# A change to a kernel

A Trainium2 kernel in raw Bass. Each change is traced through the code before it is run; then its result is given, and at the end why.

## The inputs

From the reference program:

~~~python
D_MODEL = 1024
BATCH = 1
SEQ = 256
DEPTH = 1
CHUNK = 64
CONV_WIDTH = 1024
CONV_K = 3
SSM_WIDTH = 512
SSM_GROUP = 16
SSM_GROUPS = SSM_WIDTH // SSM_GROUP
SSM_STATE = 64
DT_MIN = 1e-3
DT_MAX = 1e-1
N_BRANCHES = 2
IN_COLS = 3 * CONV_WIDTH + SSM_WIDTH + N_BRANCHES * D_MODEL
N_EXPERT_GROUPS = 4
EXPERTS_PER_GROUP = 8
N_EXPERTS = N_EXPERT_GROUPS * EXPERTS_PER_GROUP
EXPERT_FF = 512
TOP_K_INNER = 2
EPS = 1e-6
kernel_name = "hybrid_conv_s5_hiermoe_block"
_drawn_inputs = setup_inputs
def setup_inputs(seed: int = 0) -> dict:
    key = jax.random.key(seed)
    ks = jax.random.split(key, 24)
    f32 = jnp.float32
    nrm = lambda k, shape, scale: jax.random.normal(k, shape, f32) * scale
    L_, D = DEPTH, D_MODEL
    G, N, H = SSM_GROUPS, SSM_STATE, SSM_GROUP
    return {
        "x": nrm(ks[0], (BATCH, SEQ, D), 1.0),
        "norm_mix": 1.0 + nrm(ks[1], (L_, D), 0.01),
        "w_in": nrm(ks[2], (L_, D, IN_COLS), D ** -0.5),
        "conv_w": nrm(ks[3], (L_, CONV_K, 1, CONV_WIDTH), CONV_K ** -0.5),
        "conv_b": nrm(ks[4], (L_, CONV_WIDTH), 0.01),
        "w_conv_out": nrm(ks[5], (L_, CONV_WIDTH, D), CONV_WIDTH ** -0.5),
        "ssm_a_re": -0.5 + nrm(ks[6], (L_, G, N), 0.01),
        "ssm_a_im": jnp.pi * jnp.arange(N, dtype=f32)[None, None, :] + nrm(ks[7], (L_, G, N), 0.01),
        "ssm_log_dt": jax.random.uniform(ks[8], (L_, G), f32, math.log(DT_MIN), math.log(DT_MAX)),
        "ssm_b_re": nrm(ks[9], (L_, G, N, H), (2 * H) ** -0.5),
        "ssm_b_im": nrm(ks[10], (L_, G, N, H), (2 * H) ** -0.5),
        "ssm_c_re": nrm(ks[11], (L_, G, H, N), (2 * N) ** -0.5),
        "ssm_c_im": nrm(ks[12], (L_, G, H, N), (2 * N) ** -0.5),
        "ssm_d": nrm(ks[13], (L_, SSM_WIDTH), 1.0),
        "w_glu_a": nrm(ks[14], (L_, SSM_WIDTH, D), SSM_WIDTH ** -0.5),
        "w_glu_b": nrm(ks[15], (L_, SSM_WIDTH, D), SSM_WIDTH ** -0.5),
        "gate_bias": nrm(ks[16], (L_, N_BRANCHES, D), 0.01),
        "w_o": nrm(ks[17], (L_, D, D), D ** -0.5),
        "norm_ffn": 1.0 + nrm(ks[18], (L_, D), 0.01),
        "w_route_group": nrm(ks[19], (L_, D, N_EXPERT_GROUPS), D ** -0.5),
        "b_route_group": nrm(ks[20], (L_, N_EXPERT_GROUPS), 0.01),
        "w_route_expert": nrm(ks[21], (L_, D, N_EXPERTS), D ** -0.5),
        "b_route_expert": nrm(ks[22], (L_, N_EXPERTS), 0.01),
        "w_gate": nrm(jax.random.fold_in(ks[23], 0), (L_, N_EXPERTS, D, EXPERT_FF), D ** -0.5),
        "w_up": nrm(jax.random.fold_in(ks[23], 1), (L_, N_EXPERTS, D, EXPERT_FF), D ** -0.5),
        "w_down": nrm(jax.random.fold_in(ks[23], 2), (L_, N_EXPERTS, EXPERT_FF, D), EXPERT_FF ** -0.5),
        "norm_final": 1.0 + nrm(jax.random.fold_in(ks[23], 3), (D,), 0.01),
    }
def setup_inputs(seed=0):
    import zlib
    import numpy as np
    out = dict(_drawn_inputs(seed))
    spreads = {}
    factors = {'conv_b': 3.541,
     'ssm_a_re': 64.0,
     'ssm_log_dt': 16.452,
     'ssm_b_re': 25.32,
     'ssm_b_im': 17.075,
     'ssm_c_im': 12.059,
     'gate_bias': 8.0,
     'norm_ffn': 2.712,
     'b_route_group': 3.612,
     'b_route_expert': 8.0,
     'norm_final': 34.49,
     'ssm_a_im': 4.196,
     'ssm_c_re': 8.0}
    for name, (base, spread) in spreads.items():
        noise = np.random.default_rng([zlib.crc32(name.encode()), seed]).standard_normal(out[name].shape)
        drawn = base * np.exp(spread * noise) if base else spread * noise
        out[name] = __import__('jax').numpy.asarray(drawn.astype(out[name].dtype))
    for name, factor in factors.items():
        out[name] = (out[name] * factor).astype(out[name].dtype)
    return out
~~~

## The kernel

This version passes the check below. Parts that the changes do not touch are left out, as marked.

~~~python
from contextlib import ExitStack
import concourse.bass as bass
from concourse import mybir
D = 1024
T = 256
P = 128
KD = D // P
TB = T // P
SSM = 512
YB = SSM // P
GROUPS, STATE, GH = 32, 64, 16
ST = GROUPS * STATE // P
NEG, EG, NE = 4, 8, 32
FF = 512
KF = FF // P
EPS = 1e-6
UNIT = 4096
# ... lines 18 to 23 left out
PACK = P // SLOTS
PACKS = NE // PACK
# ... lines 26 to 38 left out
PI_HI, PI_MID = 6.28125, 0.0019350051879882812
PI_LO = TWO_PI - PI_HI - PI_MID
ROUNDER = 12582912.0
# ... lines 42 to 49 stand in the diff
def mixer_schedule():
    mains = []
    for j in range(KD):
# ... lines 53 to 64 left out
    for g, main in enumerate(mains):
# ... lines 66 to 70 left out
def block_kernel(nc, x_in, x_columns, columns, mix, s5_b, s5_c, norm_ffn, route_w, route_b, first, last_rows, last_halves,
# ... lines 72 to 80 left out
    with ctx:
        def sb(name, shape, dt=f32):
            return ctx.enter_context(nc.sbuf_tensor(name, shape, dt))
        def sem(name):
            return ctx.enter_context(nc.semaphore(name))
        ring = sb("ring", [P, RING, UNIT])
        cols = sb("cols", [P, N_COLS])
        ident = sb("ident", [P, P])
# ... lines 89 to 95 left out
        stat = sb("stat", [P, 12])
        halfneg = sb("halfneg", [P, 2])
        minus_one = sb("minus_one", [P, TB])
        wr = sb("wr", [P, KD, NEG + NE])
        br = sb("br", [P, NEG + NE])
# ... lines 101 to 120 left out
        hT = x_region(TB * D, KD, T)
        x_sb = x_region(0, TB, D)
# ... lines 123 to 132 left out
        h2_region = region("h2_region", TB * D)
        zb = h2_region(0, 2, ST, 2 * GH)
        zc = h2_region(D, 2, YB, 2, STATE)
        s_first = h2_region(0, 4, 2, T)
        h2 = h2_region(0, TB, KD, P)
        o_sb = h2_region(0, TB, D)
# ... lines 139 to 141 left out
        mixed = m_region(0, KD, T)
        z_region = region("z_region", KD * T)
        bld = z_region(0, 2, ST, GH)
        btmp = z_region(512, 4, ST, GH)
# ... lines 146 to 151 stand in the diff
        act_sb = z_region(1536, KF, P)
        uT = late_region(KD * T, YB, T)
        g_ffn = late_region(KD * T, D)
        yT = late_region(KD * T + D, YB, T)
        extra3 = late_region(0, UNIT)
        conv_region = region("conv_region", 8 * T + 8)
        xs = conv_region(0, 2, T)
        v_sb = conv_region(2 * T, 2, T + 2)
        ct = conv_region(4 * T + 4, 2, T)
        gate = conv_region(6 * T + 4, 2, T)
# ... lines 162 to 168 stand in the diff
        weight = conv_region(1792, TB, NE)
        rank = conv_region(1856, TB, NE)
        over_no = conv_region(1920, SLOTS)
# ... lines 172 to 181 left out
        bank = [ctx.enter_context(nc.psum_tensor(f"bank{i}", [P, 512], f32)) for i in range(8)]
        loaded = [sem(f"loaded{i}") for i in range(RING)]
        extra_in = [sem(f"extra_in{i}") for i in range(4)]
        units_used = sem("units_used")
# ... lines 186 to 190 left out
        route_in = sem("route_in")
        ffn_in = sem("ffn_in")
# ... lines 193 to 199 left out
        sumsq = sem("sumsq")
        meansq = sem("meansq")
# ... lines 202 to 206 left out
        square_psum = sem("square_psum")
        diag_ready = sem("diag_ready")
        row_psum = sem("row_psum")
# ... lines 210 to 217 stand in the diff
        rho_ready = sem("rho_ready")
        angle_ready = sem("angle_ready")
        sines_ready = sem("sines_ready")
# ... lines 221 to 242 left out
        glu_psum = sem("glu_psum")
        glu_sig = sem("glu_sig")
# ... lines 245 to 256 stand in the diff
        weight_ready = sem("weight_ready")
        expin_ready = sem("expin_ready")
# ... lines 259 to 287 left out
        left_ready = sem("left_ready")
# ... lines 289 to 299 left out
        def mix_slot(u):
            return ring[:, u % MIX_RING, :]
# ... lines 302 to 304 left out
            return max(u for u in range(MIX_UNITS) if u % MIX_RING == slot)
        def mix_loaded(eng, u):
# ... lines 307 to 319 stand in the diff
        def gate_bank(what, n):
            return conv_bank(KD - 2) if what == "gb" and n + GATE_LAG >= KD else ACT_BANK
        def co_bank(n):
            return CO_BANKS[n % len(CO_BANKS)]
        def scaled_half(b, h):
            half = slice(512 * h, 512 * h + 512)
            return (h2[:, b, :, 64 * h:64 * h + 64].rearrange("p k q -> p q k"),
                    x_sb[:, b, half].rearrange("p (q k) -> p q k", k=KD),
                    g_ffn[:, half].rearrange("p (q k) -> p q k", k=KD))
        GATHER_PARTS, GATHER_BANKS = ((0, 1), (2, 3, 4), (5, 6, 7)), (4, 6, 7)
        def gathered(part):
            ks = GATHER_PARTS[part]
            return (xT[:, ks[0]:ks[-1] + 1, :],
                    bank[GATHER_BANKS[part]][:, 0:len(ks) * P].rearrange("p (k s) -> p k s", k=len(ks)))
# ... lines 334 to 338 left out
        def _(sp):
            sp.dma_start(cols[:], columns[:]).then_inc(cols_in, 16)
# ... lines 341 to 343 left out
            for c in range(U_PIECES):
                sp.dma_start(x_raw[:, 2 * c:2 * c + 2, :].rearrange("p k t -> p (k t)"), x_columns[c]).then_inc(x_cols_in[c], 16)
# ... lines 346 to 349 left out
            for u in range(1, MIX_UNITS):
                if u == 1:
                    sp.dma_start(bld.rearrange("p i t h -> p (i t h)"), s5_b[:]).then_inc(b_in, 16)
                    sp.dma_start(cld.rearrange("p i b n -> p (i b n)"), s5_c[:]).then_inc(c_in, 16)
                if u == 5:
                    sp.dma_start(wr.rearrange("p k n -> p (k n)"), route_w[:]).then_inc(route_in, 16)
                    sp.dma_start(br[:], route_b[:]).then_inc(route_in, 16)
                if u >= MIX_RING:
                    sp.wait_ge(units_used, u - MIX_RING + 1)
                sp.dma_start(mix_slot(u), mix[u]).then_inc(loaded[u % MIX_RING], 16)
# ... lines 360 to 362 left out
            def expert_source(pk, what, part):
                if what == "pair":
                    return first[part]
                if what == "rows":
                    return first[8 + part] if pk == 0 else last_rows[part]
# ... lines 368 to 371 left out
            def load_expert_unit(v):
                dst, landed = slots[slot_of(v)]
                src = expert_source(*UNITS[v])
                if v >= len(SLOT_ORDER):
                    sp.wait_ge(expert_units, v - len(SLOT_ORDER) + 1)
                elif slot_of(v) == RING + 2:
                    sp.wait_ge(residual_psum, 1)
# ... lines 379 to 386 stand in the diff
                    sp.wait_ge(units_used, last_mix_unit(slot_of(v)) + 1)
                sp.dma_start(dst[:, 0:src.shape[1]], src).then_inc(landed, 16)
            def over_load():
                with sp.Fori(1, ROUNDS) as rnd:
                    with sp.If(most_r > rnd * SLOTS):
                        with sp.Fori(0, PACKS) as it:
                            base = ((rnd - 1) * PACKS + it + 1) * PACK_UNITS
                            sp.wait_ge(over_units, base)
                            for w in range(PACK_UNITS):
                                e = w % PACK
                                view, landed = ((gate_v, over_gate), (up_v, over_up), (down_v, over_down))[w // PACK]
                                if w == 2 * PACK:
                                    sp.wait_ge(over_units, base + PACK)
                                sp.dma_start(slots[w % (2 * PACK)][0].rearrange("p (e n) -> p e n", e=1),
                                             view[:, bass.ds(it * PACK + e, 1), :]).then_inc(landed, 16)
            sp.wait_ge(s_ready, ST)
            sp.wait_ge(q_used, ST)
# ... lines 404 to 406 left out
            sp.wait_ge(most_ready, 1)
            most_r = sp.value_load(most[0:1, 0:1], min_val=0, max_val=T)
            with sp.If(most_r > SLOTS):
                sp.wait_ge(expert_units, before_last)
                over_load()
                sp.wait_ge(over_done, 1)
            for v in range(before_last, len(UNITS)):
                load_expert_unit(v)
            for b in range(TB):
                sp.wait_ge(out_dve, b + 1)
                sp.wait_ge(out_act, b + 1)
                sp.dma_start(out[0, b * P:(b + 1) * P, :], o_sb[:, b, :]).then_inc(stored, 16)
            sp.wait_ge(stored, 16 * TB)
        @block.gpsimd
        def _(pool):
# ... lines 422 to 434 left out
            nc.gpsimd.tensor_tensor(dt_t[:], eul[:], cols[:, R_LOGDT:R_LOGDT + ST], ALU.pow).then_inc(dt_ready, 1)
# ... lines 436 to 445 left out
            pool.wait_ge(meansq, 1)
            nc.gpsimd.tensor_tensor(stat[:, 4:6], stat[:, 2:4], halfneg[:], ALU.pow).then_inc(rstd, 1)
# ... lines 448 to 453 left out
            def state_sums(t):
                s, sp = state(t), sprod[:, t % 2]
                pool.wait_ge(q_ready, t + 1)
                nc.gpsimd.tensor_tensor(s[:, 0, :], s[:, 0, :], sp[:, 1, :], ALU.subtract)
                nc.gpsimd.tensor_tensor(s[:, 1, :], s[:, 1, :], sp[:, 0, :], ALU.add).then_inc(s_ready, 1)
            for t in range(ST):
                state_sums(t)
            def route_weights():
                pool.wait_ge(exp_ready, 2)
                link(nc.gpsimd.tensor_scalar(rs[:, 10, :], rs[:, 9, :], 1.0, None, ALU.add))
# ... lines 464 to 466 left out
                link(nc.gpsimd.tensor_tensor(rs[:, 14, :], rs[:, 13, :], rs[:, 9, :], ALU.mult))
                pool.wait_ge(member_ready, 1)
# ... lines 469 to 483 stand in the diff
            steps = [0]
            def link(ins):
# ... lines 486 to 489 left out
            for k in range(KD):
                if k % 2 == 0:
                    act.wait_ge(x_cols_in[k // 2], 16)
                nc.scalar.activation(h_raw[:, k, :], x_raw[:, k, :], ACT.Copy,
                                     scale=cols[:, R_GMIX + k:R_GMIX + k + 1]).then_inc(h_raw_ready, 1)
# ... lines 495 to 498 left out
            nc.scalar.activation(rstd_row, bank[0][:, 0:T], ACT.Copy).then_inc(row_ready, 1)
            act.wait_ge(bt_psum, 1)
            for i in range(2):
                ins = nc.scalar.activation(BT[:, :, i, :], bank[4 + i][:].rearrange("p (b n) -> p b n", b=YB), ACT.Copy)
            ins.then_inc(bt_ready, 1)
            def main(what, n):
                if what == "x":
# ... lines 506 to 508 left out
                    nc.scalar.activation(xs[:, n % 2, :], bank[ACT_BANK][:, 0:T], ACT.Copy).then_inc(xs_ready, 1)
                elif what == "ga":
                    act.wait_ge(ga_psum, n + 1)
                    nc.scalar.activation(mixed[:, n, :], bank[gate_bank("ga", n)][:, 0:T], ACT.Sigmoid,
                                         bias=cols[:, R_GATEB + n:R_GATEB + n + 1]).then_inc(ga_ready, 1)
                elif what == "gb":
                    act.wait_ge(gb_psum, n + 1)
                    nc.scalar.activation(gate_b[:, n, :], bank[gate_bank("gb", n)][:, 0:T], ACT.Sigmoid,
                                         bias=cols[:, R_GATEB + KD + n:R_GATEB + KD + n + 1]).then_inc(gb_ready, 1)
# ... lines 518 to 525 left out
            for b in range(TB):
                act.dma_start(x_sb[:, b, :], x_in[0, b * P:(b + 1) * P, :]).then_inc(x_in_s[b], 16)
            act.dma_start(g_ffn, norm_ffn.to_broadcast([P, D])).then_inc(ffn_in, 16)
            for n in range(KD):
                act.wait_ge(glu_psum, 2 * n + 1)
# ... lines 531 to 547 stand in the diff
                if n == 0:
                    ins = nc.scalar.activation(rt[:, :, 1, 0:NEG], rt[:, :, 0, 0:NEG], ACT.Exp)
                else:
                    ins = nc.scalar.activation(rs[:, 9, :], rs[:, 8, :], ACT.Exp)
                ins.then_inc(exp_ready, 1)
            def expert_pack(o, done, gate_used):
                for part in range(2):
                    if part == 1:
                        act.wait_ge(wselT_psum[o], done)
                        nc.scalar.activation(wselT, bank[5][:, 0:TB * P].rearrange("p (b t) -> p b t", b=TB),
                                             ACT.Copy).then_inc(wselT_ready[o], 1)
                    act.wait_ge(gather_psum[o], done * 3 - 2 + part)
                    nc.scalar.activation(*gathered(part), ACT.Copy).then_inc(xT_act[o], 1)
# ... lines 561 to 563 left out
                nc.scalar.activation(actT, bank[4][:].rearrange("p (c s) -> p c s", c=KF),
                                     ACT.Copy).then_inc(actT_ready[o], 1)
                act.wait_ge(down_psum[o], done * 2 - 1)
                nc.scalar.activation(y_sb[:, 0:512], bank[6][:], ACT.Copy).then_inc(y_act[o], 1)
# ... lines 568 to 575 left out
            for pk in range(PACKS - 1):
                expert_pack(0, pk + 1, gate_used(pk))
                if pk == 0:
                    act.dma_start(g_fin[0:1, :], norm_final.unsqueeze(0)).then_inc(fin_in, 16)
                if pk == 1:
                    for h in range(2):
                        act.wait_ge(fin_psum, h + 1)
                        nc.scalar.activation(g_fin[:, 512 * h:512 * h + 512], bank[4 + h][:], ACT.Copy).then_inc(fin_ready, 1)
# ... lines 584 to 590 left out
            def square(b, h):
                i = 2 * b + h
                nc.scalar.activation(junk[:, i], bank[i][:], ACT.Square, accum_out=stat[:, 6 + i:7 + i]).then_inc(sumsq, 1)
# ... lines 594 to 602 left out
            for b in range(TB):
                act.wait_ge(rstd, 3 + b)
                nc.scalar.activation(o_sb[:, b, 0:512], o_sb[:, b, 0:512], ACT.Copy, scale=stat[:, 4 + b:5 + b]).then_inc(out_act, 1)
        @block.vector
        def _(dve):
            steps = [0]
            def link(ins):
                steps[0] += 1
# ... lines 611 to 618 stand in the diff
                V.tensor_scalar(stat[:, 2 + b:3 + b], stat[:, 7 + 2 * b:8 + 2 * b], 1.0 / D, stat[:, b:b + 1],
                                ALU.mult, ALU.add).then_inc(meansq, 1)
            for piece in range(U_PIECES):
# ... lines 622 to 624 left out
                if piece >= 1:
                    dve.wait_ge(square_step, 2 * piece)
                    V.tensor_tensor(square_sum, squares[:, 0] if piece == 1 else square_sum, squares[:, piece], ALU.add)\
# ... lines 628 to 630 left out
            are, aim = cols[:, R_ARE:R_ARE + ST], cols[:, R_AIM:R_AIM + ST]
# ... lines 632 to 635 left out
            link(V.tensor_scalar(c(7), c(3), 1.0 / TWO_PI, ROUNDER, ALU.mult, ALU.add))
# ... lines 637 to 641 left out
            V.tensor_scalar(stat[:, 2:4], bank[1][:, 0:TB], 1.0 / D, EPS, ALU.mult, ALU.add).then_inc(meansq, 1)
# ... lines 643 to 676 left out
            for piece in range(U_PIECES):
                V.tensor_tensor(hT[:, 2 * piece:2 * piece + 2, :], h_raw[:, 2 * piece:2 * piece + 2, :],
                                rstd_row.unsqueeze(1).to_broadcast([P, 2, T]), ALU.mult).then_inc(hT_ready, 2)
# ... lines 680 to 739 left out
            def rotations(b):
# ... lines 741 to 749 left out
                V.tensor_tensor(o[1], o[1], tmp, ALU.add).then_inc(rot_ready, 1)
# ... lines 751 to 782 left out
            def y_pre(b):
                dve.wait_ge(q_used, 4 * b + 4)
                V.scalar_tensor_tensor(yT[:, b, :], uT[:, b, :], cols[:, R_SSMD + b:R_SSMD + b + 1],
                                       bank[Y_BANK][:, 0:T], ALU.mult, ALU.add).then_inc(ypre_ready, 1)
            def main(what, n):
                if what == "c" and n > 0:
                    conv(n)
                elif what == "co":
                    dve.wait_ge(ya_psum, n + 1)
                    dve.wait_ge(ga_ready, n + 1)
                    V.tensor_tensor(mixed[:, n, :], bank[co_bank(n)][:, 0:T], mixed[:, n, :], ALU.mult).then_inc(ya_ready, 1)
            for what, n in SCHEDULE:
                if what == "step":
                    s5_step(n)
                elif what == "ypre":
# ... lines 798 to 802 left out
            for n in range(KD):
                dve.wait_ge(glu_sig, n + 1)
                dve.wait_ge(glu_psum, 2 * n + 2)
                link(V.tensor_tensor(xs[:, 0, :], bank[2 * (n % 2) + 1][:, 0:T], gate[:, n % 2, :], ALU.mult))
# ... lines 807 to 826 stand in the diff
                return rt[:, :, i, 0:n]
            def first_of(values, best, n, tmp):
                for b in range(TB):
                    ins = V.scalar_tensor_tensor(tmp[:, b], values[:, b], rs[:, best, b:b + 1], from_end[:, NE - n:], ALU.is_equal, ALU.mult)
                link(ins)
                link(V.tensor_reduce(rs[:, 15, :], tmp, AX.X, ALU.max))
# ... lines 833 to 847 stand in the diff
            first_of(lg[:, :, 0:NEG], 0, NEG, rcol(5, NEG))
            for b in range(TB):
                ins = V.tensor_scalar(rt[:, b, 4, 0:NEG], rt[:, b, 5, 0:NEG], rs[:, 15, b:b + 1], MASKED, ALU.not_equal, ALU.mult)
            link(ins)
            for b in range(TB):
                ins = V.tensor_tensor(rt[:, b, 6, :].rearrange("p (g e) -> p g e", g=NEG),
                                      lg[:, b, NEG:].rearrange("p (g e) -> p g e", g=NEG),
                                      rt[:, b, 4, 0:NEG].unsqueeze(2).to_broadcast([P, NEG, EG]), ALU.add)
# ... lines 856 to 858 left out
            link(V.scalar_tensor_tensor(rcol(6), rcol(7), 3.0 * MASKED, rcol(6), ALU.mult, ALU.add))
# ... lines 860 to 862 left out
            V.tensor_tensor(member[:], rcol(7), rcol(8), ALU.add).then_inc(member_ready, 1)
            dve.wait_ge(exp_ready, 1)
            V.tensor_reduce(rs[:, 11, :], rcol(1, NEG), AX.X, ALU.add).then_inc(group_sum, 1)
# ... lines 866 to 868 left out
            V.tensor_tensor(rank, rcol(11), bank[5][:, 0:2 * NE].rearrange("p (b n) -> p b n", b=TB), ALU.add).then_inc(rank_ready, 1)
# ... lines 870 to 872 left out
            def expert_pack(o, done, number, rank_of, weight_of, weighted=None):
                shape = [P, TB, PACK, SLOTS]
                V.tensor_tensor(sel, number.unsqueeze(1).unsqueeze(1).to_broadcast(shape),
                                rank_of.unsqueeze(3).to_broadcast(shape), ALU.is_equal).then_inc(sel_ready[o], 1)
# ... lines 877 to 880 left out
                V.tensor_tensor(wsel, sel, weight_of.unsqueeze(3).to_broadcast(shape), ALU.mult).then_inc(wsel_ready[o], 1)
# ... lines 882 to 889 left out
                V.tensor_copy(y_sb[:, 512:D], bank[7][:]).then_inc(y_dve[o], 1)
# ... lines 891 to 897 left out
            def over_experts():
                V.tensor_scalar(over_no, slot_no[:], float(SLOTS), None, ALU.add).then_inc(over_slots, 1)
                with dve.Fori(1, ROUNDS) as rnd:
                    with dve.If(most_r > rnd * SLOTS):
# ... lines 902 to 905 left out
                        V.tensor_scalar(over_no, over_no, float(SLOTS), None, ALU.add).then_inc(over_slots, 1)
# ... lines 907 to 914 left out
            def times_gain(b, h):
                half = slice(512 * h, 512 * h + 512)
                V.tensor_tensor(o_sb[:, b, half], bank[2 * b + h][:], g_fin[:, half], ALU.mult).then_inc(fg_ready, 1)
            def scaled_right(b):
                V.scalar_tensor_tensor(o_sb[:, b, 512:D], bank[2 * b + 1][:], stat[:, 4 + b:5 + b], g_fin[:, 512:D],
                                       ALU.mult, ALU.mult).then_inc(out_dve, 1)
            for b in range(TB):
# ... lines 922 to 932 stand in the diff
                scaled_right(b)
        @block.tensor
        def _(pe):
            pe.sem_inc(over_units, PACK_UNITS)
            MM = nc.tensor.matmul
            def keep_clock(to, n):
                for _ in range(n):
                    MM(bank[to][:, 0:P], ident[:], ident[:], start=True, stop=True)
            pe.wait_ge(consts, 1)
            keep_clock(1, 7)
            owed = [0]
            def project(dst, w, n, rhs, done, kn=KD, arrives=None):
                for k in range(kn):
                    if arrives is not None:
                        pe.wait_ge(arrives, k + 1)
                    ins = MM(dst, w[:, k, n * P:(n + 1) * P], rhs[:, k, :], start=k == 0, stop=k == kn - 1)
                    if k == 0 and owed[0]:
                        ins.then_inc(units_used, owed[0])
# ... lines 951 to 1036 left out
            def scan_in(b):
# ... lines 1038 to 1043 left out
                for i in range(2):
                    for q in range(4):
                        ins = MM(bank[4 + q][:, i * T:(i + 1) * T], BT[row_tile(q), b, i, :], uT[row_tile(q), b, :],
                                 start=True, stop=True)
                ins.then_inc(bu_psum, 4)
            def scan_out(b):
# ... lines 1050 to 1052 left out
                for i in range(2):
                    for q in range(4):
                        ins = MM(bank[Y_BANK][row_tile(q), 0:T], CT[:, i, b, row_tile(q)], state(4 * b + q)[:, i, :],
                                 start=i == 0, stop=i == 1)
                ins.then_inc(q_used, 4)
            for what, n in SCHEDULE:
                if what == "bu":
                    scan_in(n)
                elif what == "out":
                    scan_out(n)
                elif what not in ("step", "ypre", "gelu"):
# ... lines 1064 to 1081 stand in the diff
                    pe.wait_ge(ya_ready, 7 + n)
                if n >= 2:
                    pe.wait_ge(mixed_ready, n - 1)
                mix_loaded(pe, U_GLU[n // 4])
                for i in range(2):
# ... lines 1087 to 1127 stand in the diff
            MM(bank[5][:, NE:2 * NE], upper16[:], member[:, 1, :], start=False, stop=True)
            MM(bank[5][:, 2 * NE:3 * NE], ones16[:], member[:, 0, :], start=True, stop=False)
            MM(bank[5][:, 2 * NE:3 * NE], ones16[:], member[:, 1, :], start=False, stop=True).then_inc(rank_psum, 1)
            keep_clock(7, 7)
# ... lines 1132 to 1138 left out
            def quarter(e):
                return slice(SLOTS * e, SLOTS * e + SLOTS)
            def gather(o, ks):
                for k in ks:
                    part = GATHER_PARTS.index(next(p for p in GATHER_PARTS if k in p))
# ... lines 1144 to 1245 left out
            def last_down():
                first = units_before(PACKS - 1, ("gate", "up"))
# ... lines 1248 to 1261 left out
            def main_loaded(pk):
                def of(i):
                    first = units_before(pk) + PACK * i
# ... lines 1265 to 1275 left out
            def spread_gain():
                pe.wait_ge(fin_in, 16)
                for h in range(2):
                    MM(bank[4 + h][:], ones[0:1, :], g_fin[0:1, 512 * h:512 * h + 512], start=True, stop=True).then_inc(fin_psum, 1)
# ... lines 1280 to 1293 left out
def in_tiles(w, tiles, columns):
    return w.reshape(tiles, P, columns).transpose(1, 0, 2).reshape(P, tiles * columns)
def laid_out(inputs):
    import numpy as np
    one = {name: np.asarray(a)[0] if name not in ("norm_final",) else np.asarray(a) for name, a in inputs.items()}
    def column(vector):
        return vector.reshape(-1, P).T
# ... lines 1301 to 1321 stand in the diff
        return w.reshape(PACK, P, parts_of, -1).transpose(2, 1, 0, 3)
    gate, up = pack_of("w_gate", 0, 4), pack_of("w_up", 0, 4)
    pairs = np.stack([gate, up], axis=1).reshape(8, P, UNIT)
    first = np.concatenate([pairs, pack_of("w_down", 0, KF).reshape(KF, P, UNIT)])
    last = pack_of("w_down", PACKS - 1, KF)
# ... lines 1327 to 1333 stand in the diff
def kernel(**inputs):
    import numpy as np
# ... lines 1336 to 1339 left out
    for name, laid in laid_out(inputs).items():
        a = np.ascontiguousarray(laid)
        arrays[f"in_{name}"] = a
        args.append(nc.dram_tensor(f"in_{name}", a.shape, mybir.dt.from_np(a.dtype), kind="ExternalInput").ap())
    args.append(nc.dram_tensor("out_dram", (1, T, D), mybir.dt.float32, kind="ExternalOutput").ap())
# ... lines 1345 to 1347 left out
~~~

## The check

Each version is built for the chip and then run in the instruction-level simulator with its race detector on. The run must end, and the outputs must be finite and agree with the reference within bounds. A version can fail by a data race, a semaphore race, a deadlock, NaN or inf, wrong values, a read of memory that it has not written, or a refusal by the build. The simulator fills memory that was never written with NaN and refuses most reads of bytes that still belong to an earlier tile.

## Change 1, to the kernel above

~~~diff
--- before.py
+++ after.py
@@ -42,8 +42,8 @@
 PI_CLAMP = 3.1415925
 EULER = 2.718281828459045
 MASKED = -1.0e30
-R_GMIX, R_ARE, R_AIM, R_LOGDT, R_CONVW, R_CONVB, R_GATEB, R_SSMD, N_COLS = 0, 8, 24, 40, 56, 80, 88, 104, 108
-EVEN_BANKS, ODD_BANKS = (0, 1, 4, 5), (2, 3, 6, 7)
+R_GMIX, R_ARE, R_AIM, R_LOGDT, R_CONVW, R_CONVB, R_GATEB, R_SSMD, R_GFFN, N_COLS = \
+    0, 8, 24, 40, 56, 80, 88, 104, 108, 116
 N_LOGITS = NEG + NE
 STATES_KEPT = 6
 GATE_LAG = 2
@@ -146,6 +146,7 @@
         cld = z_region(1536, 2, YB, STATE)
         z_sb = z_region(0, KD, T)
         xT = z_region(0, KD, P)
+        x2_junk = z_region(0, 4, 512)
         y_sb = z_region(0, D)
         silu = z_region(1024, FF)
         actT = z_region(1024, KF, P)
@@ -162,7 +163,6 @@
         rt = conv_region(0, TB, 12, NE)
         lg = rt[:, :, 2:4, :].rearrange("p b i n -> p b (i n)")[:, :, 0:N_LOGITS]
         g_fin = conv_region(0, D)
-        lgT = conv_region(1024, T)[0:N_LOGITS, :]
         sel = conv_region(1024, TB, PACK, SLOTS)
         wsel = conv_region(1280, TB, PACK, SLOTS)
         wselT = conv_region(1536, TB, P)
@@ -210,8 +210,6 @@
         row_ready = sem("row_ready")
         hT_ready = sem("hT_ready")
         dt_ready = sem("dt_ready")
-        hT_act = sem("hT_act")
-        hT_dve = sem("hT_dve")
         u_psum = sem("u_psum")
         u_ready = sem("u_ready")
         expo_ready = sem("expo_ready")
@@ -245,12 +243,12 @@
         mixed_ready = sem("mixed_ready")
         wo_psum = sem("wo_psum")
         x2_ready = sem("x2_ready")
-        xg_dve = sem("xg_dve")
         xg_pool = sem("xg_pool")
         h2_ready = sem("h2_ready")
-        h2T_psum = sem("h2T_psum")
-        lgT_psum = sem("lgT_psum")
-        lgT_ready = sem("lgT_ready")
+        wr_ready = sem("wr_ready")
+        x2T_psum = sem("x2T_psum")
+        x2T_act = sem("x2T_act")
+        x2T_dve = sem("x2T_dve")
         logits_psum = sem("logits_psum")
         residual_psum = sem("residual_psum")
         group_sum = sem("group_sum")
@@ -307,13 +305,15 @@
             eng.wait_ge(loaded[u % MIX_RING], 16 * transfers_to(u % MIX_RING, range(u + 1)))
         def w8(u):
             return mix_slot(u).rearrange("p (k n) -> p k n", k=KD)
-        def w4(u):
-            return mix_slot(u).rearrange("p (k n) -> p k n", k=4)
         U_U, U_PARTS, U_CO, U_GLU, U_WO = 0, {"x": 1, "b": 2, "c": 3, "ga": 4, "gb": 5}, 11, (13, 14), (15, 16)
         def glu_half(u):
             return mix_slot(u).rearrange("p (i k n) -> p i k n", i=2, k=4)
-        def psum_half(i):
-            return bank[i // 2][:, (i % 2) * T:(i % 2) * T + T]
+        QUARTERS = [(h, b) for h in range(2) for b in range(TB)]
+        def half_of(h):
+            return slice(512 * h, 512 * h + 512)
+        def turned_tokens(h, b, c0, c1):
+            return (hT[:, 4 * h + c0:4 * h + c1, b * P:(b + 1) * P],
+                    bank[2 * b + h][:, c0 * P:c1 * P].rearrange("p (k t) -> p k t", t=P))
         ACT_BANK, Y_BANK, CO_BANKS = 0, 3, (0, 2, 1)
         def conv_bank(j):
             return 1 + j % 2
@@ -379,8 +379,7 @@
                     sp.wait_ge(h2_ready, TB)
                 elif slot_of(v) == RING + 3:
                     sp.wait_ge(units_used, MIX_UNITS)
-                    sp.wait_ge(xg_pool, TB)
-                    sp.wait_ge(xg_dve, TB)
+                    sp.wait_ge(xg_pool, 2 * TB)
                 elif slot_of(v) == MIX_RING:
                     sp.wait_ge(mixed_ready, KD)
                 elif slot_of(v) < RING:
@@ -469,15 +468,22 @@
                 nc.gpsimd.tensor_tensor(rt[:, :, 9, :], rt[:, :, 7, :], rs[:, 13, :].unsqueeze(2).to_broadcast([P, TB, NE]), ALU.mult)
                 link(nc.gpsimd.tensor_tensor(rt[:, :, 10, :], rt[:, :, 8, :], rs[:, 14, :].unsqueeze(2).to_broadcast([P, TB, NE]), ALU.mult))
                 nc.gpsimd.tensor_tensor(weight, rt[:, :, 9, :], rt[:, :, 10, :], ALU.add).then_inc(weight_ready, 1)
+            pool.wait_ge(route_in, 32)
+            nc.gpsimd.tensor_tensor(wr[:], wr[:], cols[:, R_GFFN:R_GFFN + KD].unsqueeze(2).to_broadcast([P, KD, N_LOGITS]),
+                                    ALU.mult).then_inc(wr_ready, 1)
+            def times_gain(i):
+                h, b = QUARTERS[i]
+                pool.wait_ge(x2_ready, i + 1)
+                nc.gpsimd.tensor_tensor(*scaled_half(b, h), ALU.mult).then_inc(xg_pool, 1)
             pool.wait_ge(ffn_in, 16)
-            for b in range(TB):
-                pool.wait_ge(x2_ready, 2 * b + 1)
-                nc.gpsimd.tensor_tensor(*scaled_half(b, 0), ALU.mult).then_inc(xg_pool, 1)
-            pool.wait_ge(meansq, 2)
+            for i in range(3):
+                times_gain(i)
+            pool.wait_ge(meansq, 1 + TB)
             nc.gpsimd.tensor_tensor(stat[:, 4:6], stat[:, 2:4], halfneg[:], ALU.pow).then_inc(rstd, 1)
+            times_gain(3)
             route_weights()
             for b in range(TB):
-                pool.wait_ge(meansq, 3 + b)
+                pool.wait_ge(meansq, 2 + TB + b)
                 nc.gpsimd.tensor_tensor(stat[:, 4 + b:5 + b], stat[:, 2 + b:3 + b], halfneg[:, 0:1], ALU.pow).then_inc(rstd, 1)
         @block.scalar
         def _(act):
@@ -531,17 +537,15 @@
                 if n >= 2:
                     act.wait_ge(mixed_ready, n - 1)
                 nc.scalar.activation(gate[:, n % 2, :], bank[2 * (n % 2)][:, 0:T], ACT.Sigmoid).then_inc(glu_sig, 1)
-            for b in range(TB):
-                act.wait_ge(x2_ready, 2 * (b + 1))
-                if b:
-                    act.wait_ge(sumsq, b)
-                nc.scalar.activation(y_sb, x_sb[:, b, :], ACT.Square, accum_out=stat[:, b:b + 1]).then_inc(sumsq, 1)
-            for k in EVEN_BANKS:
-                act.wait_ge(h2T_psum, k - k % 2 + 2)
-                nc.scalar.activation(hT[:, k, :], psum_half(8 + k), ACT.Copy).then_inc(hT_act, 1)
-            act.wait_ge(h2T_psum, KD)
+            for i, (h, b) in enumerate(QUARTERS):
+                act.wait_ge(x2_ready, i + 1)
+                nc.scalar.activation(x2_junk[:, i], x_sb[:, b, half_of(h)], ACT.Square,
+                                     accum_out=stat[:, 6 + 2 * b + h:7 + 2 * b + h]).then_inc(sumsq, 1)
+                act.wait_ge(x2T_psum, i + 1)
+                nc.scalar.activation(*turned_tokens(h, b, 0 if i < 3 else 2, 4), ACT.Copy).then_inc(x2T_act, 1)
             act.wait_ge(rstd, 2)
             for b in range(TB):
+                act.wait_ge(xg_pool, 3 + b)
                 nc.scalar.activation(h2[:, b], h2[:, b], ACT.Copy, scale=stat[:, 4 + b:5 + b]).then_inc(h2_ready, 1)
             for n in range(2):
                 act.wait_ge(expin_ready, n + 1)
@@ -611,8 +615,6 @@
                 ins.then_inc(dve_step, 1)
                 dve.wait_ge(dve_step, steps[0])
             V = nc.vector
-            def mean_square():
-                V.tensor_scalar(stat[:, 2:4], stat[:, 0:2], 1.0 / D, EPS, ALU.mult, ALU.add).then_inc(meansq, 1)
             def left_mean(b):
                 V.tensor_scalar(stat[:, b:b + 1], stat[:, 6 + 2 * b:7 + 2 * b], 1.0 / D, EPS, ALU.mult, ALU.add).then_inc(left_ready, 1)
             def row_mean(b):
@@ -807,20 +809,22 @@
                 link(V.tensor_tensor(xs[:, 1, :], xs[:, 0, :], gate_b[:, n, :], ALU.mult))
                 V.tensor_tensor(mixed[:, n, :], mixed[:, n, :], xs[:, 1, :], ALU.add).then_inc(mixed_ready, 1)
                 dve.wait_ge(mixed_ready, n + 1)
-            dve.wait_ge(ffn_in, 16)
             for b in range(TB):
                 dve.wait_ge(x_in_s[b], 16)
-                for h in range(2):
-                    xs_h = x_sb[:, b, 512 * h:512 * h + 512]
-                    dve.wait_ge(wo_psum, 2 * b + h + 1)
-                    V.tensor_tensor(xs_h, bank[4 + 2 * b + h][:], xs_h, ALU.add).then_inc(x2_ready, 1)
-                dve.wait_ge(x2_ready, 2 * b + 2)
-                V.tensor_tensor(*scaled_half(b, 1), ALU.mult).then_inc(xg_dve, 1)
-            dve.wait_ge(sumsq, 2)
-            mean_square()
-            for k in ODD_BANKS:
-                dve.wait_ge(h2T_psum, k - k % 2 + 2)
-                V.tensor_copy(hT[:, k, :], psum_half(8 + k)).then_inc(hT_dve, 1)
+            for i, (h, b) in enumerate(QUARTERS):
+                dve.wait_ge(wo_psum, i + 1)
+                V.tensor_tensor(x_sb[:, b, half_of(h)], bank[4 + 2 * b + h][:], x_sb[:, b, half_of(h)], ALU.add).then_inc(x2_ready, 1)
+                if h == 0:
+                    dve.wait_ge(sumsq, i + 1)
+                    left_mean(b)
+                    dve.wait_ge(left_ready, i + 1)
+                elif b == 0:
+                    dve.wait_ge(sumsq, i + 1)
+                    row_mean(b)
+            dve.wait_ge(x2T_psum, 2 * TB)
+            V.tensor_copy(*turned_tokens(1, 1, 0, 2)).then_inc(x2T_dve, 1)
+            dve.wait_ge(sumsq, 2 * TB)
+            row_mean(1)
             def per_token(ap, n):
                 return ap.unsqueeze(2).to_broadcast([P, TB, n])
             def rcol(i, n=NE):
@@ -833,15 +837,12 @@
             def first_match(hot, values, best, n, tmp):
                 first_of(values, best, n, tmp)
                 link(V.tensor_tensor(hot, tmp, per_token(rs[:, 15, :], n), ALU.is_equal))
-            dve.wait_ge(lgT_psum, 1)
-            V.tensor_copy(lgT, bank[4][0:N_LOGITS, 0:T]).then_inc(lgT_ready, 1)
-            dve.wait_ge(logits_psum, 1)
             dve.wait_ge(route_in, 32)
-            logits = bank[4][:, T:T + TB * N_LOGITS].rearrange("p (b n) -> p b n", b=TB)
             dve.wait_ge(rstd, 2)
             for b in range(TB):
                 r = stat[:, 4 + b:5 + b]
-                ins = V.scalar_tensor_tensor(lg[:, b, :], logits[:, b, :], r, br[:], ALU.mult, ALU.add)
+                dve.wait_ge(logits_psum, b + 1)
+                ins = V.scalar_tensor_tensor(lg[:, b, :], bank[4 + 2 * b][:, 0:N_LOGITS], r, br[:], ALU.mult, ALU.add)
             link(ins)
             link(V.tensor_reduce(rs[:, 0, :], lg[:, :, 0:NEG], AX.X, ALU.max))
             V.tensor_tensor(rcol(0, NEG), lg[:, :, 0:NEG], per_token(rs[:, 0, :], NEG), ALU.subtract).then_inc(expin_ready, 1)
@@ -922,11 +923,11 @@
                 dve.wait_ge(moe_psum, b + 1)
                 times_gain(b, 0)
             for b in range(TB):
-                dve.wait_ge(sumsq, 2 + 1 + b)
+                dve.wait_ge(sumsq, 2 * TB + 1 + b)
                 left_mean(b)
-            dve.wait_ge(left_ready, TB)
-            for b in range(TB):
-                dve.wait_ge(sumsq, 2 + 3 + b)
+            dve.wait_ge(left_ready, 2 * TB)
+            for b in range(TB):
+                dve.wait_ge(sumsq, 2 * TB + 3 + b)
                 row_mean(b)
             for b in range(TB):
                 dve.wait_ge(rstd, 3 + b)
@@ -1064,18 +1065,35 @@
                     main(what, n)
                 if (what, n) == ("c", 0):
                     state_matrices()
-            def project_out(k):
-                pe.wait_ge(mixed_ready, k + 1)
-                mix_loaded(pe, U_WO[k // 4])
-                for b in range(TB):
-                    for h in range(2):
-                        ins = MM(bank[4 + 2 * b + h][:], mixed[:, k, b * P:(b + 1) * P],
-                                 w4(U_WO[k // 4])[:, k % 4, 512 * h:512 * h + 512], start=k == 0, stop=k == KD - 1)
-                        if owed[0]:
-                            ins.then_inc(units_used, owed[0])
-                            owed[0] = 0
-                        if k == KD - 1:
-                            ins.then_inc(wo_psum, 1)
+            def project_out(h, b, ks):
+                mix_loaded(pe, U_WO[h])
+                for k in ks:
+                    if (h, b) == (0, 0):
+                        pe.wait_ge(mixed_ready, k + 1)
+                    ins = MM(bank[4 + 2 * b + h][:], mixed[:, k, b * P:(b + 1) * P], w8(U_WO[h])[:, k, :],
+                             start=k == 0, stop=k == KD - 1)
+                    if owed[0]:
+                        ins.then_inc(units_used, owed[0])
+                        owed[0] = 0
+                    if k == KD - 1:
+                        ins.then_inc(wo_psum, 1)
+            def turn_tokens(h, b):
+                pe.wait_ge(x2_ready, 2 * h + b + 1)
+                for c in range(4):
+                    ins = nc.tensor.transpose(bank[2 * b + h][:, c * P:(c + 1) * P],
+                                              x_sb[:, b, 512 * h + c * P:512 * h + (c + 1) * P], ident[:])
+                ins.then_inc(x2T_psum, 1)
+            def route_product(h, b):
+                for c in range(4):
+                    if (h, b) == (1, 1) and c == 0:
+                        pe.wait_ge(x2T_dve, 1)
+                    elif c == 0 or ((h, b) == (1, 1) and c == 2):
+                        pe.wait_ge(x2T_act, 2 * h + b + 1)
+                    k = 4 * h + c
+                    ins = MM(bank[4 + 2 * b][:, 0:N_LOGITS], hT[:, k, b * P:(b + 1) * P], wr[:, k, :],
+                             start=k == 0, stop=k == KD - 1)
+                if h == 1:
+                    ins.then_inc(logits_psum, 1)
             pe.wait_ge(y_ready, YB)
             for n in range(KD):
                 if n < 2:
@@ -1087,41 +1105,32 @@
                     project(bank[2 * (n % 2) + i][:, 0:T], glu_half(U_GLU[n // 4])[:, i], n % 4, yT, glu_psum, YB)
                 if n % 4 == 3:
                     owed[0] += 1
-            for k in range(KD):
-                project_out(k)
-                if k == 3:
-                    owed[0] += 1
+            project_out(0, 0, range(KD))
+            project_out(0, 1, range(4))
+            turn_tokens(0, 0)
+            project_out(0, 1, range(4, KD))
+            owed[0] += 1
+            pe.wait_ge(wr_ready, 1)
+            project_out(1, 0, range(3))
+            route_product(0, 0)
+            turn_tokens(0, 1)
+            project_out(1, 0, range(3, KD))
+            project_out(1, 1, range(3))
+            route_product(0, 1)
+            turn_tokens(1, 0)
+            project_out(1, 1, range(3, 7))
+            route_product(1, 0)
+            project_out(1, 1, range(7, KD))
             pe.wait_ge(wo_psum, 2 * TB)
             pe.sem_inc(units_used, 1)
-            for b in range(TB):
-                keep_clock(0, (2, 5)[b])
-                pe.wait_ge(xg_pool, b + 1)
-                pe.wait_ge(xg_dve, b + 1)
-                for k in range(KD):
-                    if b == 0 and k % 2 == 0:
-                        pe.wait_ge(x2_ready, k // 2 + 1)
-                    ins = nc.tensor.transpose(psum_half(8 + k)[:, b * P:(b + 1) * P], h2[:, b, k, :], ident[:])
-                    if b == TB - 1:
-                        ins.then_inc(h2T_psum, 1)
-            pe.wait_ge(route_in, 32)
-            for k in range(KD):
-                if k in EVEN_BANKS:
-                    pe.wait_ge(hT_act, max(2, EVEN_BANKS.index(k) + 1))
-                else:
-                    pe.wait_ge(hT_dve, ODD_BANKS.index(k) + 1)
-                ins = MM(bank[4][0:N_LOGITS, 0:T], wr[:, k, :], hT[:, k, :], start=k == 0, stop=k == KD - 1)
-            ins.then_inc(lgT_psum, 1)
+            keep_clock(5, 4)
+            turn_tokens(1, 1)
+            route_product(1, 1)
             for b in range(TB):
                 for h in range(2):
-                    ins = MM(bank[2 * b + h][:], ident[:], x_sb[:, b, 512 * h:512 * h + 512], start=True, stop=True)
-                    if (b, h) == (0, 0):
-                        pe.wait_ge(lgT_ready, 1)
-                        for c in range(TB):
-                            ins = nc.tensor.transpose(bank[4][:, T + c * N_LOGITS:T + (c + 1) * N_LOGITS],
-                                                      lgT[:, c * P:(c + 1) * P], ident[0:N_LOGITS, 0:N_LOGITS])
-                        ins.then_inc(logits_psum, 1)
+                    ins = MM(bank[2 * b + h][:], ident[:], x_sb[:, b, half_of(h)], start=True, stop=True)
             ins.then_inc(residual_psum, 1)
-            keep_clock(7, 14)
+            keep_clock(7, 9)
             pe.wait_ge(member_ready, 1)
             MM(bank[5][:, 0:NE], upper16[:], member[:, 0, :], start=True, stop=True)
             MM(bank[5][:, NE:2 * NE], ones16[:], member[:, 0, :], start=True, stop=False)
@@ -1301,21 +1310,21 @@
     log_dt = np.repeat(one["ssm_log_dt"].reshape(ST, 2).T, STATE, axis=0)
     columns = np.concatenate([column(one["norm_mix"]), column(one["ssm_a_re"]), column(one["ssm_a_im"]), log_dt,
                               column(one["conv_w"]), column(one["conv_b"]), column(one["gate_bias"]),
-                              column(one["ssm_d"])], axis=1)
+                              column(one["ssm_d"]), column(one["norm_ffn"])], axis=1)
     def in_part(c0):
         return in_tiles(one["w_in"][:, c0:c0 + 512], KD, 512)
     def conv_out(h):
         return in_tiles(one["w_conv_out"][:, 512 * h:512 * h + 512], KD, 512)
     def glu(h):
         return np.concatenate([in_tiles(one[w][:, 512 * h:512 * h + 512], YB, 512) for w in ("w_glu_b", "w_glu_a")], axis=1)
-    def out_rows(h):
-        return in_tiles(one["w_o"][512 * h:512 * h + 512], 4, D)
+    def out_columns(h):
+        return in_tiles(one["w_o"][:, 512 * h:512 * h + 512], KD, 512)
     parts = [0, D, 2 * D, 3 * D + SSM, 3 * D + SSM + D]
     mix = np.stack([in_part(3 * D)] + [in_part(c0 + 512 * half) for half in range(2) for c0 in parts]
-                   + [conv_out(0), conv_out(1), glu(0), glu(1), out_rows(0), out_rows(1)])
+                   + [conv_out(0), conv_out(1), glu(0), glu(1), out_columns(0), out_columns(1)])
     s5_b = np.stack([one[b].reshape(ST, P, GH).transpose(1, 0, 2) for b in ("ssm_b_re", "ssm_b_im")], axis=1)
     s5_c = np.stack([one[c].reshape(YB, P, STATE).transpose(1, 0, 2) for c in ("ssm_c_re", "ssm_c_im")], axis=1)
-    route_w = np.concatenate([one["w_route_group"], one["w_route_expert"]], axis=1).reshape(P, KD * N_LOGITS)
+    route_w = np.concatenate([one["w_route_group"], one["w_route_expert"]], axis=1)
     route_b = np.tile(np.concatenate([one["b_route_group"], one["b_route_expert"]]), (P, 1))
     def pack_of(name, pk, parts_of):
         w = one[name][pk * PACK:(pk + 1) * PACK]
@@ -1327,7 +1336,7 @@
     halves = last[KF - 1].reshape(P, PACK, 2, 512).transpose(2, 0, 1, 3)
     x_columns = one["x"].reshape(T, U_PIECES, 2, P).transpose(1, 3, 2, 0).reshape(U_PIECES, P, 2 * T)
     return {"x": inputs["x"], "x_columns": x_columns, "columns": columns, "mix": mix, "s5_b": s5_b.reshape(P, -1), "s5_c": s5_c.reshape(P, -1),
-            "norm_ffn": inputs["norm_ffn"], "route_w": route_w, "route_b": route_b, "first": first,
+            "norm_ffn": inputs["norm_ffn"], "route_w": in_tiles(route_w, KD, N_LOGITS), "route_b": route_b, "first": first,
             "last_rows": last[:KF - 1].reshape(KF - 1, P, UNIT), "last_halves": halves.reshape(2, P, UNIT // 2),
             "w_gate": inputs["w_gate"], "w_up": inputs["w_up"], "w_down": inputs["w_down"],
             "norm_final": inputs["norm_final"]}
~~~

### Trace

1. The hunks, in order.
- Constants: new `R_GFFN` = 108, `N_COLS` 116; `EVEN_BANKS`/`ODD_BANKS` go.
- `x2_junk` = z_region(0, 4, 512) added; `lgT` removed.
- Semaphores: `hT_act`, `hT_dve`, `xg_dve`, `h2T_psum`, `lgT_*` go; `wr_ready`, `x2T_psum`, `x2T_act`, `x2T_dve` come.
- Helpers: `QUARTERS` = (0,0),(0,1),(1,0),(1,1) as (h,b); `turned_tokens` maps bank[2b+h] to hT.
- SP: slot RING+3 waits `xg_pool` 4.
- Pool: scales `wr` by the gain; four `times_gain`; `meansq` thresholds shift.
- ACT: per-quarter Square into stat[6+2b+h], copy to hT; h2 scaling waits `xg_pool`.
- DVE: residual adds per quarter, `left_mean`/`row_mean`, logits from bank[4+2b].
- Tail: `sumsq`, `left_ready` thresholds shift.
- PE: `project_out`, `turn_tokens`, `route_product` interleaved.
- Host: gain column, w_o by columns, `route_w` tiled.

2. Layouts. `out_columns` is [128, 8·512] = UNIT, and `w8[:, k, :]` is 512 wide. hT[:, 4h+c] holds feature (4h+c)·128+p, which matches `in_tiles(route_w, ...)` and `column(norm_ffn)`. Columns total 108+8 = 116. `x2_junk` is 2048 = KD·T. Pool operands are all SBUF. Shapes agree.

3. Counts. `wo_psum` increments come in PE order (0,0),(0,1),(1,0),(1,1), so quarter i pairs with i+1, and `2*h+b+1` equals i+1. `meansq`: 1 at the start, `row_mean(0)` makes 2, `row_mean(1)` makes 3 = 1+TB; the tail waits 4 and 5. `sumsq` reaches 4, the tail waits 5, 6, 7, 8. `left_ready` reaches 2, the tail waits 4. `units_used`: one owed after half 0, one `sem_inc`, two in total as before. The totals are consistent.

4. Deadlock? PE `turn_tokens(0,0)` needs `x2_ready` 1, which needs `wo_psum` 1, already issued. DVE after add 0 needs `sumsq` 1, from ACT Square 0, which needs only `x2_ready` 1. `route_product(0,0)` needs `x2T_act` 1, after `x2T_psum` 1. `turn_tokens(0,1)` needs `x2_ready` 2: `wo_psum` 2 is issued, ACT Square 1 follows copy 0. `turn_tokens(1,0)` needs `wo_psum` 3, issued two calls earlier. `turn_tokens(1,1)` follows `wo_psum` 4. Pool: `meansq` 3 needs `sumsq` 4, and ACT Square 3 needs no Pool result. `rstd` 2 precedes `times_gain(3)`, which gives the `xg_pool` 4 that ACT awaits. No cycle forms.

5. Banks of `project_out`: (0,0) bank 4, (0,1) bank 6, (1,0) bank 5, (1,1) bank 7. `route_product` writes bank 4 for b=0 and bank 6 for b=1. Is bank 4 free when `route_product(0,0)` writes it? It waits `x2T_act` 1, behind `x2T_psum` 1, behind `x2_ready` 1, the DVE add that read bank 4. Bank 6 follows the same chain with count 2. The open groups sit in different banks: bank 5 beside bank 4, bank 7 beside banks 6 and 4. No `start=True` lands in bank 4 or 6 between the halves of a logits group; `keep_clock(5, 4)` hits bank 5 only. Bank 5's reader, add 2, finished before `turn_tokens(1,0)` passed `x2_ready` 3, so `keep_clock` is ordered after it.

6. Transposes write banks 0, 2, 1, 3, last read by the GLU stage. `project_out(0,0)` waited `mixed_ready` 8, which follows the linked DVE reads and `glu_sig` 8. These writes are ordered after the GLU readers. The residual matmuls overwrite banks 0 to 3 after `route_product(1,1)` waited `x2T_dve` 1 and `x2T_act` 4, which covers every copy out of them.

7. The last quarter. `turned_tokens(1,1,c0,c1)` reads bank[2·1+1] = bank 3. ACT at i=3:
`act.wait_ge(x2T_psum, i + 1)` then `activation(*turned_tokens(h, b, 0 if i < 3 else 2, 4), ACT.Copy)` reads bank 3, columns 256:512, all 128 partitions.
DVE: `dve.wait_ge(x2T_psum, 2 * TB)` then `V.tensor_copy(*turned_tokens(1, 1, 0, 2))` reads bank 3, columns 0:256, all 128 partitions.
Both wait for the same value, `x2T_psum` = 4. Does anything order the two reads? ACT's copy is preceded by Square 3, which waits only `x2_ready` 4; ACT never waits `x2T_dve`. DVE's last `sumsq` wait before the copy is 3 (i=2); `dve.wait_ge(sumsq, 2 * TB)` comes after the copy, and even that counts the Square, not ACT's copy. DVE never waits `x2T_act`. One increment releases both engines onto bank 3. The Trainium skill, "PSUM — Partial Sum Buffer", states that any two different engines on one bank × quadrant collide, ScalarE read with VectorE read included and at disjoint columns too, with wrong data for the readers. The removed code kept ACT on k 0,1,4,5 and DVE on k 2,3,6,7, which `psum_half(8 + k)` maps to banks 4, 6 and banks 5, 7: whole banks per engine. The new split by columns gives that up. This is an unordered bank conflict.

8. Logits reads. DVE reads bank 4 after `logits_psum` 1 and `rstd` 2, while PE writes banks 6 or 0 to 3; bank 6 after count 2. `keep_clock(7, 9)` follows `x2_ready` 4, the read of bank 7. Different banks throughout.

9. `stat`. Squares write columns 6, 8, 7, 9 for i = 0..3. `left_mean(b)` reads 6+2b after `sumsq` b+1. `row_mean(0)` reads stat[7] after `sumsq` 3 and stat[0] after the `left_ready` 1 wait; `row_mean(1)` reads stat[9] after `sumsq` 4. The tail Squares rewrite 6..9 after routing, which depends on `rstd` 2 and so on these reads. The writes to stat[2:4] follow the early Pool read through the `rstd` chain.

10. `h2` and `wr`. ACT scales h2[:, b] after `xg_pool` 3+b: count 3 covers quarters (0,0),(0,1),(1,0), both halves of b=0, and count 4 covers b=1. `wr` is scaled after `route_in` 32, both DMAs, and PE waits `wr_ready` 1. Pool's wait for the `cols` load is in lines left out; it already reads `cols` for `dt_t` earlier.

11. `x2_junk` and hT. The old Square wrote `y_sb` at z_region 0 at this point; the new one extends to 2048, over `z_sb`, whose readers precede `ya_ready` and `mixed_ready` 8. Each i has its own slice, so the dropped `sumsq` wait leaves no overlap. hT writes follow `x2_ready` 1, after the mixer's projections; which slot aliases hT or x_sb for the SP loads is in lines left out.

12. Weighing. Counts, layouts, operands and the wait graph close. One fault stands: step 7, ACT and DVE reading bank 3 on the same `x2T_psum` value with no edge between them. The missing order holds on every schedule, and it arises before any output is formed. Wrong values would only be a consequence. The remaining doubt is whether the detector flags two reads at disjoint columns of one bank; the hardware rule counts them as a collision. The forecast is a PSUM bank conflict, reported as a data race.

Verdict before the run: it fails with a data race (chance of passing: 17 in 100).

### Result

The version failed with a data race.

~~~text
PsumBankConflict: PSUM bank conflict (core 0): Activation READ(bank3) and the earlier DVE READ(bank3) both use PSUM bank 3, partitions 0-31, and nothing orders them: the earlier instruction is DVE instruction #362 and engine Activation is only synchronized with DVE instructions through #361.
Prior Instruction I-1510 : DVE TensorCopy wait:S[x2T_psum]>=4 out=[dt.float32@x_region_set+3200:[[4096, 128], [256, 2], [1, 128]]] in=[dt.float32@bank3_set:[[512, 128], [1, 256]]]  update:S[x2T_dve]++1
Current Instruction I-616 : ACT Activation wait:S[x2T_psum]>=4 out=[dt.float32@x_region_set+3712:[[4096, 128], [256, 2], [1, 128]]] in=[dt.float32@bank3_set+256:[[512, 128], [1, 256]], 0, 1, 0] func=ActivationFunctionType.Copy  update:S[x2T_act]++1
~~~

## Trying a fix

Step 7 found this fault. In the message, DVE #362 is the `TensorCopy` of bank 3's columns 0:256, and Activation knows DVE only through #361. A repair can order the two copies. `route_product(1, 1)` takes DVE's half first, so ACT should wait for `x2T_dve`.

~~~diff
--- before.py
+++ after.py
@@ -543,4 +543,6 @@
                                      accum_out=stat[:, 6 + 2 * b + h:7 + 2 * b + h]).then_inc(sumsq, 1)
                 act.wait_ge(x2T_psum, i + 1)
+                if i == 3:
+                    act.wait_ge(x2T_dve, 1)
                 nc.scalar.activation(*turned_tokens(h, b, 0 if i < 3 else 2, 4), ACT.Copy).then_inc(x2T_act, 1)
             act.wait_ge(rstd, 2)
~~~

The DVE copy raises `x2T_dve` on completion, so the ACT copy of bank 3 starts after that read. No cycle forms: before its copy DVE needs `sumsq` 3 and `x2T_psum` 4, and neither depends on ACT's fourth copy. The `sumsq` 4 behind it comes from the Square in front of the new wait. No count changes. The first error may have hidden an alias in left-out lines; the printed waits and banks close, so a pass is likely. Chance of passing: 85 in 100.

The patched version passed the check.

The run confirms that the wait closes the conflict on bank 3 and that no second failure shows in the simulator; the patched version was not run on a chip. The patch cures the fault: the two reads now have an order. It gives up the overlap of the two half-copies of the last quarter. DVE could instead wait for `x2T_act` 4 before its copy, also without a cycle.

## Why change 1 failed

The deciding rule is from the Trainium skill, "PSUM — Partial Sum Buffer": two engines that access one bank × quadrant at the same time collide, read against read and at disjoint columns included. Before the change, `EVEN_BANKS` and `ODD_BANKS` gave each engine whole banks. A chip would be harmed when the reads overlap: the same page reports status 1004 and wrong read data.

The trace in hindsight. Step 7 decided it. Two remarks in step 4 are wrong, though its conclusion stands. `wo_psum` 3 is issued three calls before `turn_tokens(1, 0)`, not two. ACT Square 3 does depend on a Pool result, because PE waits `wr_ready` 1 before `project_out(1, 0, range(3))`; Pool raises it before its wait for `meansq` 3, so no cycle forms. The result settles the doubt of step 12: the detector flags two reads at disjoint columns of one bank. Steps 10 and 11 rested on left-out lines (Pool's wait for `cols`, the readers of `z_sb`, the slot aliases), and step 3 took the earlier semaphore counts from the old thresholds. The patched version keeps those lines and passes in the simulator. The trace named no second fault.

To carry over. When a change splits a PSUM evacuation between ScalarE and VectorE, work out the bank index of each engine's source. Two reads of one bank by two engines in the same 32-partition quadrant, at disjoint columns too, need an order between them, or else separate banks or quadrants.
